# A change to a kernel

A Trainium2 kernel in Tile for eight cores. Each change is traced through the code before it is run; then its result is given, and at the end why.

## The inputs

From the reference program:

~~~python
D_MODEL = 1024
BATCH = 1
SEQ = 256
DEPTH = 2
RET_HEADS = 4
RET_QK_DIM = D_MODEL // RET_HEADS
RET_V_DIM = 2 * RET_QK_DIM
RET_QK_TOTAL = RET_HEADS * RET_QK_DIM
RET_V_TOTAL = RET_HEADS * RET_V_DIM
RET_IN_COLS = 2 * RET_QK_TOTAL + 2 * RET_V_TOTAL
RET_CHUNK = 128
ROPE_BASE = 10000.0
CONV_WIDTH = 3
D_FF = 7 * D_MODEL // 2
N_EXPERTS = 8
TOP_K = 2
NORM_EPS = 1e-6
kernel_name = "hybrid_retention_shortconv_moe"
_drawn_inputs = setup_float32
def setup_float32(seed: int = 0) -> dict:
    key = jax.random.key(0)
    ks = jax.random.split(key, 24)
    def w(k, shape, fan_in):
        return jax.random.normal(k, shape, jnp.float32) * (fan_in ** -0.5)
    def gain(k):
        return 1.0 + 0.02 * jax.random.normal(k, (D_MODEL,), jnp.float32)
    return {
        "x": jax.random.normal(ks[0], (BATCH, SEQ, D_MODEL), jnp.float32),
        "norm_mix0": gain(ks[1]),
        "ret_w_in": w(ks[2], (D_MODEL, RET_IN_COLS), D_MODEL),
        "ret_w_out": w(ks[3], (RET_V_TOTAL, D_MODEL), RET_V_TOTAL),
        "norm_ffn0": gain(ks[4]),
        "ffn_w_gate": w(ks[5], (D_MODEL, D_FF), D_MODEL),
        "ffn_w_up": w(ks[6], (D_MODEL, D_FF), D_MODEL),
        "ffn_w_down": w(ks[7], (D_FF, D_MODEL), D_FF),
        "norm_mix1": gain(ks[8]),
        "conv_w_in": w(ks[9], (D_MODEL, 3 * D_MODEL), D_MODEL),
        "conv_w": w(ks[10], (CONV_WIDTH, D_MODEL), CONV_WIDTH),
        "conv_w_out": w(ks[11], (D_MODEL, D_MODEL), D_MODEL),
        "norm_ffn1": gain(ks[12]),
        "moe_router": w(ks[13], (D_MODEL, N_EXPERTS), D_MODEL),
        "moe_w_gate": w(ks[14], (N_EXPERTS, D_MODEL, D_FF), D_MODEL),
        "moe_w_up": w(ks[15], (N_EXPERTS, D_MODEL, D_FF), D_MODEL),
        "moe_w_down": w(ks[16], (N_EXPERTS, D_FF, D_MODEL), D_FF),
        "norm_final": gain(ks[17]),
    }
def setup_float32(seed=0):
    import zlib
    import numpy as np
    out = dict(_drawn_inputs(seed))
    spreads = {}
    factors = {}
    for name, (base, spread) in spreads.items():
        noise = np.random.default_rng([zlib.crc32(name.encode()), seed]).standard_normal(out[name].shape)
        drawn = base * np.exp(spread * noise) if base else spread * noise
        out[name] = __import__('jax').numpy.asarray(drawn.astype(out[name].dtype))
    for name, factor in factors.items():
        out[name] = (out[name] * factor).astype(out[name].dtype)
    return out
def setup_inputs():
    return {k: jnp.asarray(v).astype(jnp.bfloat16) for k, v in setup_float32(0).items()}
~~~

## The kernel

This version passes the check below. Parts that the changes do not touch are left out, as marked.

~~~python
import numpy as np
import ml_dtypes
from concourse import mybir
import concourse.bass as bass
BF = mybir.dt.bfloat16
HF = mybir.dt.float16
F32 = mybir.dt.float32
I32 = mybir.dt.int32
U32 = mybir.dt.uint32
ALU = mybir.AluOpType
ACT = mybir.ActivationFunctionType
AX = mybir.AxisListType
CORES = ("core_a", "core_b", "hbm")
EPS = 1e-6
SYNC = mybir.DependencyInfo(mybir.DependencyClass.Sync, mybir.DependencyReason.DATA)
D = 1024
FF = 3584
def input_shard_spec():
    return {
        "ret_w_out": (CORES, None),
        "norm_ffn0": (CORES,),
        "ffn_w_gate": (None, CORES),
# ... lines 23 to 32 left out
def _tables():
    d = 256
    inv = 10000.0 ** (-np.arange(0, d, 2, dtype=np.float64) / d)
    ang = inv[:, None] * np.arange(256, dtype=np.float64)[None, :]
    rope = np.concatenate([np.cos(ang), np.sin(ang)], axis=1)
    lg = np.log(1.0 - 2.0 ** (-5.0 - np.arange(4, dtype=np.float64)))
    diff = np.arange(256)[None, :] - np.arange(128)[:, None]
    dec = np.where(diff[None] >= 0, np.exp(np.maximum(diff, 0)[None] * lg[:, None, None]), 0.0) / 16.0
    dec = np.repeat(dec, 2, axis=0).reshape(8 * 128, 256)
    hot = np.zeros((8, 128, 16), np.float32)
    for r in range(8):
        hot[r, :, r] = 1.0
        hot[r, :, 8] = r
    sel = np.zeros((8, 8, 128), np.float32)
    for r in range(8):
        h = r // 2
        sel[r, 2 * h:2 * h + 2] = 1.0 / 512
    bf = ml_dtypes.bfloat16
    return rope.astype(bf), dec.astype(bf), hot.reshape(8 * 128, 16), sel.reshape(64, 128).astype(bf)
def kernel(tc, ins, outs):
    nc = tc.nc
    tabs = [nc.inline_tensor(t, name=f"tab{i}") for i, t in enumerate(_tables())]
    with tc.sbuf_pool(name="persist", bufs=1) as P, tc.sbuf_pool(name="big", bufs=1) as BP:
        bufs = [
            P.tile([128, 2, 8, 128], BF, name="rX"),
            P.tile([128, 2, 8, 128], BF, name="gX"),
            P.tile([128, 8, 2, 128], BF, name="h3all"),
            P.tile([8, 256], BF, name="ssr"),
            P.tile([8, 256], F32, name="ss1"),
            P.tile([8, 256], F32, name="ss2"),
            P.tile([128, 8, 18], F32, name="lgr"),
        ]
        with tc.collective(replica_groups=[list(range(8))], shared_outs=[t[:] for t in bufs], sems=26) as cc:
            with tc.manual_schedule():
                _body(tc, ins, outs[0], cc, P, BP, bufs, tabs)
def _body(tc, ins, out, cc, P, BP, bufs, tabs):
    nc = tc.nc
    V, S, G, T, Y = nc.vector, nc.scalar, nc.gpsimd, nc.tensor, nc.sync
    x = ins["x"]
    sems = list(cc.sems)
    rX, gX, h3all, ssr, ss1, ss2, lgr = bufs
    rope_d, dec_d, hot_d, sel_d = tabs
    def quarters(t):
        v = t[:].rearrange("p a b c -> p (a b c)")
        return [v[:, q * 512:(q + 1) * 512].rearrange("p (r f) -> p r f", r=8) for q in range(4)]
    mr, fin = quarters(rX), quarters(gX)
    WGU = 16384
    E0 = 7 * WGU
    R4, R5, R6 = 4 * WGU, 5 * WGU, 6 * WGU
    place = {
        "wq": E0, "wro": E0 + 16384, "wfg": E0 + 20480, "wfd": E0 + 34816, "wci": E0 + 43008, "wco": E0 + 49152,
        "t1": R6, "t2": R6 + 2048, "gt": R6 + 4096, "sg": R6 + 6144, "qk": R6 + 8192, "diag": R6 + 10240,
        "rb0": R6 + 11264, "mask": R6 + 12288, "junk": R6 + 13312, "dec2": R6 + 15360,
        "x_sb": R5, "xT": R5 + 4096, "v": R5 + 8192, "osq": R5 + 9216, "aT": R5 + 10240, "orb": R5 + 11264,
        "rope": R5 + 12288, "dec": R5 + 13312, "sT": R5 + 13824, "orow": R5 + 14592, "xo": R5 + 15104,
        "tg": E0 + 1024, "ts": E0 + 3072, "hh": E0 + 5120, "h1g": E0, "rb1": E0 + 8192,
        "r2": E0 + 9216, "cg": E0 + 10240, "u": E0 + 11264, "yv": E0 + 12320, "yb": E0 + 13344, "yT": E0 + 14368,
        "h3s": E0 + 14880, "lgs": E0 + 15392,
        "xg": E0 + 7168, "xTo": E0 + 13344, "gfr": E0 + 47104, "hT": E0, "wd0": E0 + 16384, "wd1": E0 + 30720, "wd2": 0, "wd3": WGU, "hgf": E0 + 45056, "yt": E0 + 49152,
    }
    def sb(shape, dt, name, bufs=1, tag=None):
        if name in place:
            return BP.tile(shape, dt, name=name, offset=place[name], tag=name, bufs=bufs)
        return P.tile(shape, dt, name=name, tag=tag or name, bufs=bufs)
    def xch(dst, src, **kw):
        sem = sems.pop(0)
        inc = cc.remote_dma_broadcast_einops(dst, src, remote_sem=sem, **kw)
        cc.wait_inc(sem, inc, acquire=[dst])
    def a2a(dst, src):
        xch(dst, src, rearrange="R P S F -> S P R F")
    def ag(dst, src):
        xch(dst, src, repeat="R p f -> S p R f")
    def ag_rows(dst, src):
        xch(dst, src, repeat="R p f -> S (R p) f")
    WINDOW = 6
    queue = []
    def ld(dst, src):
        i = Y.dma_start(out=dst, in_=src)
        if len(queue) >= WINDOW:
            tc.add_manual_dep(i.ins, queue[-WINDOW].name, SYNC, reason="bounded prefetch queue")
        queue.append(i.ins)
    x_src = x[0].rearrange("(h p) d -> p h d", p=128)
    x_sb = sb([128, 2, 1024], BF, "x_sb")
    gl0 = sb([8, 128], BF, "gl0")
    gl = sb([13, 128], BF, "gl")
    for h in range(2):
        Y.dma_start(out=x_sb[:, h, :], in_=x_src[:, h, :])
    S.dma_start(out=gl0[:], in_=ins["norm_mix0"].rearrange("(k p) -> k p", p=128))
    S.dma_start(out=gl[0:8, :], in_=ins["norm_ffn1"].rearrange("(k p) -> k p", p=128))
    S.dma_start(out=gl[8:9, :], in_=ins["norm_ffn0"].rearrange("(o d) -> o d", o=1))
    S.dma_start(out=gl[9:10, :], in_=ins["norm_mix1"].rearrange("(o d) -> o d", o=1))
    S.dma_start(out=gl[10:13, :], in_=ins["conv_w"][:, :])
    pid = Y.partition_id()
    hd = pid // 2
    wq = sb([128, 8, 1024], BF, "wq")
    win = ins["ret_w_in"].rearrange("(k p) c -> p k c", p=128)
    rope = sb([128, 2, 256], BF, "rope")
    dec = sb([128, 256], BF, "dec")
    sel = sb([8, 128], BF, "sel")
    xo = sb([128, 2, 128], BF, "xo")
    wro = sb([128, 2, 1024], BF, "wro")
    wfg = sb([128, 8, 896], BF, "wfg")
    wfd = sb([112, 4, 1024], BF, "wfd")
    wci = sb([128, 8, 384], BF, "wci")
    wco = sb([128, 1024], BF, "wco")
    rtr = sb([128, 8], BF, "rtr")
    hot = sb([128, 16], F32, "hot")
    offs = [1024 + hd * 256, hd * 256, 2048 + pid * 256, 4096 + pid * 256]
    for j, o in enumerate(offs):
        for kh in range(2):
# ... lines 143 to 145 left out
        if j == 1:
            Y.dma_start(out=dec[:], in_=dec_d[bass.ds(pid * 128, 128), :])
    for e in range(2):
        Y.dma_start(out=wro[:, e, :], in_=ins["ret_w_out"][e * 128:(e + 1) * 128, :])
    Y.dma_start(out=sel[:], in_=sel_d[bass.ds(pid * 8, 8), :])
    Y.dma_start(out=xo[:], in_=x_src[:, :, bass.ds(pid * 128, 128)])
    gsrc = ins["ffn_w_gate"].rearrange("(k p) c -> p k c", p=128)
    usrc = ins["ffn_w_up"].rearrange("(k p) c -> p k c", p=128)
    for k in range(8):
        ld(wfg[:, k, 0:448], gsrc[:, k, :])
        ld(wfg[:, k, 448:896], usrc[:, k, :])
    for kk in range(4):
        for j in range(2):
            ld(wfd[:, kk, j * 512:(j + 1) * 512], ins["ffn_w_down"][kk * 112:(kk + 1) * 112, j * 512:(j + 1) * 512])
    wcs = ins["conv_w_in"].rearrange("(k p) c -> p k c", p=128)
    for j in (1, 2, 0):
        for kh in range(4):
            ld(wci[:, kh * 2:kh * 2 + 2, j * 128:(j + 1) * 128], wcs[:, kh * 2:kh * 2 + 2, bass.ds(j * 1024 + pid * 128, 128)])
    for e in range(2):
        ld(wco[:, e * 512:(e + 1) * 512], ins["conv_w_out"][:, e * 512:(e + 1) * 512])
    ld(rtr[:], ins["moe_router"][:, :])
    ld(hot[:], hot_d[bass.ds(pid * 128, 128), :])
    wgs = ins["moe_w_gate"][0].rearrange("(k p) f -> p k f", p=128)
    wus = ins["moe_w_up"][0].rearrange("(k p) f -> p k f", p=128)
    wgu = []
    def load_gu(c):
        t = BP.tile([128, 8, 2, 512], BF, name=f"wgu{c}", offset=c * WGU, tag=f"wgu{c}")
        wgu.append(t)
        for k in range(8):
            ld(t[:, k, 0, :], wgs[:, k, c * 512:(c + 1) * 512])
            ld(t[:, k, 1, :], wus[:, k, c * 512:(c + 1) * 512])
    for c in range(5):
        load_gu(c)
    ident = sb([128, 128], BF, "ident")
    identf = sb([128, 128], F32, "identf")
    ident8 = sb([128, 128], BF, "ident8")
    upper = sb([128, 128], BF, "upper")
    ones = sb([128, 128], BF, "ones")
    onesf = sb([128, 128], F32, "onesf")
# ... lines 185 to 190 left out
    G.affine_select(out=identf[:], in_=identf[:], compare_op=ALU.not_equal, fill=1.0, base=0, pattern=[[-1, 128]], channel_multiplier=1)
    V.tensor_copy(ident[:], identf[:])
    V.memset(epst[:], EPS)
    V.memset(onesf[:], 1.0)
    V.memset(ones[:], 1.0)
    V.memset(onesd[:], 1.0 / D)
    G.memset(upper[:], 0.0)
    G.affine_select(out=upper[:], in_=upper[:], compare_op=ALU.is_ge, fill=1.0, base=0, pattern=[[-1, 128]], channel_multiplier=1)
    G.iota(iota[:], pattern=[[1, 256]], base=0, channel_multiplier=0, allow_small_or_imprecise_dtypes=True)
    G.tensor_scalar(ident8[:], identf[:], 0.125, None, op0=ALU.mult)
    scr = sb([128, 1], F32, "scr")
    def rsqrt(o, i, scale=1.0):
        S.activation(o, i, ACT.Abs_reciprocal_sqrt, scale=scale, bias=epst[:])
    def preload(f):
        S.activation(scr[:], epst[:], f)
    xTo = sb([128, 256], F32, "xTo")
    xg = sb([128, 256], F32, "xg")
    h1T = sb([128, 256], F32, "h1T")
    h2T = sb([128, 256], F32, "h2T")
    h3T = sb([128, 256], F32, "h3T")
    hg = sb([128, 256], BF, "hg")
    sqT = sb([128, 256], F32, "sqT")
    ssrow = sb([1, 256], F32, "ssrow")
    rbc = sb([128, 256], F32, "rbc")
    gfin = sb([128, 1024], BF, "gfin")
    g8 = sb([128, 24], F32, "g8")
    rtg = sb([128, 8], F32, "rtg")
    with tc.psum_pool(name="pw", bufs=1) as PW:
        psa = tc.psum_pool(name="psa", bufs=7)
        PS = psa.__enter__()
        wt = PW.tile([128, 512], F32, name="wt")
        def ps():
            return PS.tile([128, 512], F32, name="ps", tag="ps")
        def psb():
            return PS.tile([128, 1024], BF, name="psb", tag="ps")
        def warm(n):
            for _ in range(n):
                T.matmul(wt[:], zer[:, 0:128], zer[:], start=True, stop=True)
# ... lines 229 to 231 left out
        ssq = sb([128, 2], F32, "ssq")
        rt = sb([128, 2], F32, "rt")
        rt2 = sb([128, 2], F32, "rt2")
        junk = sb([128, 1024], BF, "junk")
        xT = sb([128, 8, 256], BF, "xT")
        pts = [psb(), psb()]
        def xtr(h):
            for k in range(8):
                T.transpose(pts[k // 4][:, (k % 4) * 256 + h * 128:(k % 4) * 256 + h * 128 + 128], x_sb[:, h, k * 128:(k + 1) * 128], ident[:])
        xtr(0)
        S.activation(junk[:], x_sb[:, 0, :], ACT.Square, accum_out=ssq[:, 0:1])
        pg = psb()
        T.transpose(pg[:, 0:8], gl0[:], ident[0:8, 0:8])
        V.tensor_copy(g8[:, 0:8], pg[:, 0:8])
        xtr(1)
        for k in range(8):
# ... lines 248 to 250 left out
            else:
                V.tensor_scalar(xT[:, k, :], src, g8[:, k:k + 1], None, op0=ALU.mult)
        S.activation(junk[:], x_sb[:, 1, :], ACT.Square, accum_out=ssq[:, 1:2])
        rsqrt(rt[:], ssq[:], 1.0 / D)
        preload(ACT.Silu)
        diag = sb([128, 256], F32, "diag")
        G.tensor_tensor(rt2[:], rt[:], rt[:], op=ALU.mult)
        for h in range(2):
            G.tensor_scalar(diag[:, h * 128:(h + 1) * 128], identf[:], rt[:, h:h + 1], None, op0=ALU.mult)
        def proj(col, pdst, c0):
            for k in range(8):
                T.matmul(pdst[:, c0:c0 + 256], wq[:, k, col:col + 128], xT[:, k, :], start=(k == 0), stop=(k == 7))
        qk = sb([128, 2, 2, 256], BF, "qk")
        t1 = sb([128, 2, 256], F32, "t1")
        t2 = sb([128, 2, 256], F32, "t2")
        cos = rope[:, 0:1, :].to_broadcast([128, 2, 256])
        sin = rope[:, 1:2, :].to_broadcast([128, 2, 256])
        rb0 = sb([128, 256], F32, "rb0")
        mask = sb([128, 256], F32, "mask")
        dec2 = sb([128, 128], F32, "dec2")
        for w in range(2):
# ... lines 272 to 277 left out
            V.tensor_tensor(qk[:, w, 0, :], t1[:, 0, :], t2[:, 1, :], op=ALU.subtract)
            V.tensor_tensor(qk[:, w, 1, :], t1[:, 1, :], t2[:, 0, :], op=ALU.add)
        v = sb([128, 2, 256], BF, "v")
        pv_ = ps()
        for h in range(2):
            for k in range(8):
                T.matmul(pv_[:, h * 256:(h + 1) * 256], xT[:, k, h * 128:(h + 1) * 128], wq[:, k, 512:768], start=(k == 0), stop=(k == 7))
        S.copy(v[:], pv_[:].rearrange("p (a b) -> p a b", a=2))
        pr = ps()
        T.matmul(pr[:, 0:256], onesf[:], diag[:], start=True, stop=True)
        S.copy(rb0[:], pr[:, 0:256])
        G.tensor_tensor(mask[:], dec[:], rb0[:], op=ALU.mult)
        G.tensor_tensor(dec2[:], dec[:, 0:128], rb0[:, 128:256], op=ALU.mult)
        pS = ps()
        for dt in range(2):
            T.matmul(pS[:, 0:256], qk[:, 0, dt, 0:128], qk[:, 1, dt, :], start=(dt == 0), stop=(dt == 1))
        for dt in range(2):
            T.matmul(pS[:, 256:384], qk[:, 0, dt, 128:256], qk[:, 1, dt, 128:256], start=(dt == 0), stop=(dt == 1))
        sT = sb([128, 384], BF, "sT")
        V.scalar_tensor_tensor(sT[:, 0:256], pS[:, 0:256], rt2[:, 0:1], mask[:], op0=ALU.mult, op1=ALU.mult)
        V.scalar_tensor_tensor(sT[:, 256:384], pS[:, 256:384], rt2[:, 1:2], dec2[:], op0=ALU.mult, op1=ALU.mult)
        pgt = ps()
        for dt in range(2):
            proj(768 + dt * 128, pgt, dt * 256)
        gt = sb([128, 2, 256], F32, "gt")
        sg = sb([128, 2, 256], F32, "sg")
        V.tensor_tensor(gt[:], pgt[:].rearrange("p (a b) -> p a b", a=2), rb0[:].unsqueeze(1).to_broadcast([128, 2, 256]), op=ALU.mult)
        S.activation(sg[:], gt[:], ACT.Silu)
# ... lines 306 to 309 left out
        H = [slice(0, 128), slice(128, 256)]
# ... lines 311 to 327 left out
        sgo = sb([128, 2, 8, 128], BF, "sgo", tag="b4")
        orb = sb([128, 256], F32, "orb")
        def banks():
            return [ps(), ps()]
        def col(pp_, r):
            return pp_[r // 4][:, (r % 4) * 128:(r % 4 + 1) * 128]
        def v4(t):
            return t[:].rearrange("p (a b) -> p a b", a=4)
        def bc(t, h, n, parts=128):
            return t[0:parts, H[h]].unsqueeze(1).to_broadcast([parts, n, 128])
        pyo = []
# ... lines 339 to 344 left out
        ptx = psb()
# ... lines 346 to 350 left out
        S.activation(xg[:], ptx[:, 0:256], ACT.Copy, scale=g8[:, 16:17])
# ... lines 352 to 358 left out
        for c in range(5, 7):
            load_gu(c)
        warm(5)
        def psum8(h):
            p = ps()
            for r in range(8):
                T.matmul(p[:, 0:128], ident[:], rX[:, h, r, :], start=(r == 0), stop=(r == 7))
            return p
        def ssum(hT_, dst_ss, h):
            S.activation(sqT[:, H[h]], hT_[:, H[h]], ACT.Square)
            p = ps()
            T.matmul(p[0:1, 0:128], onesf[:, 0:1], sqT[:, H[h]], start=True, stop=True)
            S.copy(ssrow[:, H[h]], p[0:1, 0:128])
            ag_rows(dst_ss[:, H[h]], ssrow[:, H[h]])
        def rstd(dst, ss, h):
            p2 = ps()
            T.matmul(p2[:, 0:128], onesd[:], ss[:, H[h]], start=True, stop=True)
            rsqrt(dst[:, H[h]], p2[:, 0:128])
        def res1(h):
            p = psum8(h)
            V.scalar_tensor_tensor(hg[:, H[h]], p[:, 0:128], g8[:, 16:17], xg[:, H[h]], op0=ALU.mult, op1=ALU.add)
            ag(gX[:, h], hg[:, H[h]])
            V.tensor_tensor(h1T[:, H[h]], p[:, 0:128], xTo[:, H[h]], op=ALU.add)
        h1g = sb([128, 256], F32, "h1g")
# ... lines 383 to 386 left out
        V.tensor_scalar(h1g[:], h1T[:], g8[:, 17:18], None, op0=ALU.mult)
        warm(3)
        hh = sb([112, 2, 4, 128], HF, "hh")
        tgs = {}
        def gu(h, mm):
            pgu = ps()
            for j in range(2):
                m = mm * 2 + j
                for w in range(2):
                    c = w * 448 + m * 112
                    for k in range(8):
                        T.matmul(pgu[0:112, (j * 2 + w) * 128:(j * 2 + w + 1) * 128], wfg[:, k, c:c + 112], gX[:, h, k, :],
                                 start=(k == 0), stop=(k == 7))
            tgs[h, mm] = pgu[0:112, :].rearrange("p (j w f) -> p j w f", j=2, w=2)
        def act(h, mm):
            pv4 = tgs[h, mm]
            tg = sb([112, 2, 128], F32, "tg", bufs=2)
            ts_ = sb([112, 2, 128], F32, "ts", bufs=2)
            V.tensor_tensor(tg[:], pv4[:, :, 0, :], bc(rbc, h, 2, 112), op=ALU.mult)
            S.activation(ts_[:], tg[:], ACT.Silu)
            V.tensor_tensor(hh[:, h, mm * 2:mm * 2 + 2, :], ts_[:], pv4[:, :, 1, :], op=ALU.mult)
        sg2 = sb([128, 2, 8, 128], BF, "sg2", tag="b4")
        def evac8(dst, py):
            S.copy(dst[:, 0:4, :], v4(py[0]))
            V.tensor_copy(dst[:, 4:8, :], v4(py[1]))
        def down(h):
            py = banks()
            for r in range(8):
                for k in range(4):
                    T.matmul(col(py, r), wfd[:, k, r * 128:(r + 1) * 128], hh[:, h, k, :], start=(k == 0), stop=(k == 3))
            evac8(sg2[:, h], py)
            a2a(rX[:, h], sg2[:, h])
        def res2(h):
            p = psum8(h)
            V.tensor_tensor(h2T[:, H[h]], p[:, 0:128], rbc[:, H[h]], op=ALU.mult)
            V.scalar_tensor_tensor(hg[:, H[h]], h2T[:, H[h]], g8[:, 17:18], h1g[:, H[h]], op0=ALU.mult, op1=ALU.add)
            ag(gX[:, h], hg[:, H[h]])
            V.tensor_tensor(h2T[:, H[h]], h2T[:, H[h]], h1T[:, H[h]], op=ALU.add)
        gu(0, 0)
        rstd(rbc, ss1, 0)
        rstd(rbc, ss1, 1)
        preload(ACT.Silu)
        act(0, 0)
        gu(0, 1)
# ... lines 431 to 440 left out
        rb1 = sb([128, 256], F32, "rb1")
# ... lines 442 to 446 left out
        yT = sb([128, 256], BF, "yT")
        G.memset(u[:, 0:2], 0.0)
        sg3 = sb([128, 2, 8, 128], BF, "sg3", tag="b4")
        def conv_in(h):
            pc = ps()
            for j in (1, 2, 0):
                for k in range(8):
                    T.matmul(pc[:, j * 128:(j + 1) * 128], wci[:, k, j * 128:(j + 1) * 128], gX[:, h, k, :], start=(k == 0), stop=(k == 7))
            return pc
        def conv_mid(h, pc):
            hs = H[h]
            b0 = h * 128
            V.tensor_tensor(r2[:, hs], rb1[:, hs], rb1[:, hs], op=ALU.mult)
            V.tensor_tensor(cg[:, hs], pc[:, 128:256], r2[:, hs], op=ALU.mult)
            V.tensor_tensor(u[:, b0 + 2:b0 + 130], cg[:, hs], pc[:, 256:384], op=ALU.mult)
            V.tensor_scalar(yv[:, hs], u[:, b0 + 2:b0 + 130], g8[:, 20:21], None, op0=ALU.mult)
            V.scalar_tensor_tensor(yv[:, hs], u[:, b0 + 1:b0 + 129], g8[:, 19:20], yv[:, hs], op0=ALU.mult, op1=ALU.add)
            V.scalar_tensor_tensor(yv[:, hs], u[:, b0:b0 + 128], g8[:, 18:19], yv[:, hs], op0=ALU.mult, op1=ALU.add)
            V.tensor_tensor(yb[:, hs], pc[:, 0:128], rb1[:, hs], op=ALU.mult)
            V.tensor_tensor(yT[:, hs], yv[:, hs], yb[:, hs], op=ALU.mult)
        def conv_out(h):
            py = banks()
            for r in range(8):
                T.matmul(col(py, r), wco[:, r * 128:(r + 1) * 128], yT[:, H[h]], start=True, stop=True)
            evac8(sg3[:, h], py)
            a2a(rX[:, h], sg3[:, h])
        pcA = conv_in(0)
        rstd(rb1, ss2, 0)
# ... lines 475 to 480 left out
        rstd(rb1, ss2, 1)
# ... lines 482 to 509 left out
        psa.__exit__(None, None, None)
        psb_ = tc.psum_pool(name="psb", bufs=1, reuse_waits="tile")
        PB = psb_.__enter__()
        def ps():
            return PB.tile([128, 512], F32, name="ps", tag="ps", bufs=2)
        def psb():
            return PB.tile([128, 1024], BF, name="psb", tag="ps", bufs=2)
        dd = [PB.tile([128, 512], F32, name=f"dd{i}") for i in range(5)]
        for t in dd:
            T.matmul(t[:], zer[:, 0:128], zer[:], start=True, stop=True)
        warm(6)
        lg = sb([128, 18], F32, "lg")
# ... lines 522 to 545 left out
        pos = sb([128, 2], F32, "pos")
# ... lines 547 to 558 left out
        def dyn(ap):
            return ap.shape_from_register(sr)
# ... lines 561 to 573 left out
        wd = [sb([128, 28, 256], BF, f"wd{q}") for q in range(2)]
        hT = sb([128, 28, 256], BF, "hT")
        wds = ins["moe_w_down"][0].rearrange("(k p) d -> p k d", p=128)
        def load_wd(q):
            for k2 in range(14):
                ld(wd[q][:, k2 * 2:k2 * 2 + 2, :], wds[:, k2 * 2:k2 * 2 + 2, q * 256:(q + 1) * 256])
        gfr = sb([1, 1024], BF, "gfr")
        Y.dma_start(out=gfr[:], in_=ins["norm_final"].rearrange("(o d) -> o d", o=1))
# ... lines 582 to 626 left out
        hgf = sb([128, 2, 1024], BF, "hgf")
        sqs = sb([128, 2, 4], F32, "sqs")
        jk = sb([128, 256], BF, "jk")
        def reduce_gather(q):
            h4 = sb([128, 64], BF, "h4", bufs=2)
            with nc.allow_low_precision(reason="bf16 hidden state"):
                V.tensor_reduce(h4[:], mr[q].rearrange("p r f -> p f r"), axis=AX.X, op=ALU.add)
            ag(fin[q], h4[:])
        def post(q, eng):
            fv = fin[q].rearrange("p r (h j) -> p h r j", h=2)
            for h in range(2):
                S.activation(jk[:].rearrange("p (r j) -> p r j", r=8), fv[:, h], ACT.Square, accum_out=sqs[:, h, q:q + 1])
                eng.tensor_tensor(hgf[:, h, q * 256:(q + 1) * 256].rearrange("p (r j) -> p r j", r=8), fv[:, h],
                                  gfin[:, q * 256:(q + 1) * 256].rearrange("p (r j) -> p r j", r=8), op=ALU.mult)
        snds = {}
        def down_mm(q, ks):
            pyy = dd[3:5] if q % 2 else dd[0:2]
            for k in ks:
                for dt in range(2):
                    T.matmul(dyn(pyy[dt][:, 0:256]), wd[q][:, k, dt * 128:(dt + 1) * 128],
                             dyn(hT[:, k, :]), start=(k == 0), stop=(k == 27))
        def down_evac(q):
            pyy = dd[3:5] if q % 2 else dd[0:2]
            yt = sb([128, 2, 256], BF, "yt", bufs=2)
            S.copy(yt[:, 0, :], pyy[0][:, 0:256])
            V.tensor_copy(yt[:, 1, :], pyy[1][:, 0:256])
            return yt
        def turn(yt):
            pt = psb()
            for st in range(2):
                for dt in range(2):
                    T.transpose(pt[:, st * 256 + dt * 128:st * 256 + dt * 128 + 128], yt[:, dt, st * 128:(st + 1) * 128], ident[:])
            y = sb([128, 2, 256], BF, "y", bufs=2)
            V.tensor_copy(y[:, 0, :], pt[:, 0:256])
            S.copy(y[:, 1, :], pt[:, 256:512])
            return y
        def scatter(q, y):
            snd = sb([128, 8, 64], BF, "snd", bufs=2)
            po = ps()
            for h in range(2):
                T.matmul(po[:, h * 256:(h + 1) * 256], ident8[:], h3all[:, 2 * q:2 * q + 2, h, :], start=True, stop=False)
                for st in range(2):
                    T.matmul(po[:, h * 256:(h + 1) * 256], gs[:, st, h * 128:(h + 1) * 128], y[:, st, :], start=False, stop=(st == 1))
            sv = snd[:].rearrange("p s (h j) -> p s h j", h=2)
            for h in range(2):
                src = po[:, h * 256:(h + 1) * 256].rearrange("p (s j) -> p s j", s=8)
                if h:
                    S.copy(sv[:, :, h, :], src)
                else:
                    V.tensor_copy(sv[:, :, h, :], src)
            a2a(mr[q], snd[:])
        down_mm(0, range(28))
        yt = down_evac(0)
        for q in range(1, 4):
# ... lines 681 to 684 left out
            down_mm(q, range(20, 28))
            yt = down_evac(q)
# ... lines 687 to 690 left out
        scatter(3, turn(yt))
# ... lines 692 to 696 left out
        sf = sb([128, 2], F32, "sf")
        V.tensor_reduce(sf[:], sqs[:], axis=AX.X, op=ALU.add)
        rsqrt(sf[:], sf[:], 1.0 / D)
        V.tensor_scalar(hgf[:, 0, :], hgf[:, 0, :], sf[:, 0:1], None, op0=ALU.mult)
        Y.dma_start(out=out[0, 0:128, :], in_=hgf[:, 0, :])
        V.tensor_scalar(hgf[:, 1, :], hgf[:, 1, :], sf[:, 1:2], None, op0=ALU.mult)
        S.dma_start(out=out[0, 128:256, :], in_=hgf[:, 1, :])
        psb_.__exit__(None, None, None)
~~~

## The check

Each version is built for the chip and then run in the instruction-level simulator with its race detector on. The run must end, and the outputs must be finite and agree with the reference within bounds. A version can fail by a data race, a semaphore race, a deadlock, NaN or inf, wrong values, a read of memory that it has not written, or a refusal by the build. The simulator fills memory that was never written with NaN and refuses most reads of bytes that still belong to an earlier tile. Tile gives a tile its slot at its first write; tiles of one tag take their slots in the order in which the code first writes them, while other ready work may be reordered; a deadlock over slots is found when the kernel is built.

## Change 1, to the kernel above

~~~diff
--- before.py
+++ after.py
@@ -37,7 +37,7 @@
     rope = np.concatenate([np.cos(ang), np.sin(ang)], axis=1)
     lg = np.log(1.0 - 2.0 ** (-5.0 - np.arange(4, dtype=np.float64)))
     diff = np.arange(256)[None, :] - np.arange(128)[:, None]
-    dec = np.where(diff[None] >= 0, np.exp(np.maximum(diff, 0)[None] * lg[:, None, None]), 0.0) / 16.0
+    dec = np.where(diff[None] >= 0, np.exp(np.maximum(diff, 0)[None] * lg[:, None, None]), 0.0)
     dec = np.repeat(dec, 2, axis=0).reshape(8 * 128, 256)
     hot = np.zeros((8, 128, 16), np.float32)
     for r in range(8):
@@ -48,14 +48,14 @@
         h = r // 2
         sel[r, 2 * h:2 * h + 2] = 1.0 / 512
     bf = ml_dtypes.bfloat16
-    return rope.astype(bf), dec.astype(bf), hot.reshape(8 * 128, 16), sel.reshape(64, 128).astype(bf)
+    return rope.astype(np.float16), dec.astype(np.float16), hot.reshape(8 * 128, 16), sel.reshape(64, 128).astype(bf)
 def kernel(tc, ins, outs):
     nc = tc.nc
     tabs = [nc.inline_tensor(t, name=f"tab{i}") for i, t in enumerate(_tables())]
     with tc.sbuf_pool(name="persist", bufs=1) as P, tc.sbuf_pool(name="big", bufs=1) as BP:
         bufs = [
-            P.tile([128, 2, 8, 128], BF, name="rX"),
-            P.tile([128, 2, 8, 128], BF, name="gX"),
+            P.tile([128, 2, 8, 128], HF, name="rX"),
+            P.tile([128, 2, 8, 128], HF, name="gX"),
             P.tile([128, 8, 2, 128], BF, name="h3all"),
             P.tile([8, 256], BF, name="ssr"),
             P.tile([8, 256], F32, name="ss1"),
@@ -73,7 +73,7 @@
     rX, gX, h3all, ssr, ss1, ss2, lgr = bufs
     rope_d, dec_d, hot_d, sel_d = tabs
     def quarters(t):
-        v = t[:].rearrange("p a b c -> p (a b c)")
+        v = t[:].rearrange("p a b c -> p (a b c)").bitcast(BF)
         return [v[:, q * 512:(q + 1) * 512].rearrange("p (r f) -> p r f", r=8) for q in range(4)]
     mr, fin = quarters(rX), quarters(gX)
     WGU = 16384
@@ -81,14 +81,14 @@
     R4, R5, R6 = 4 * WGU, 5 * WGU, 6 * WGU
     place = {
         "wq": E0, "wro": E0 + 16384, "wfg": E0 + 20480, "wfd": E0 + 34816, "wci": E0 + 43008, "wco": E0 + 49152,
-        "t1": R6, "t2": R6 + 2048, "gt": R6 + 4096, "sg": R6 + 6144, "qk": R6 + 8192, "diag": R6 + 10240,
-        "rb0": R6 + 11264, "mask": R6 + 12288, "junk": R6 + 13312, "dec2": R6 + 15360,
+        "t1": R6, "t2": R6 + 2048, "xn": R4, "sg": R6 + 6144, "qk": R6 + 8192, "diag": R6 + 10240,
+        "junk": R6 + 13312,
         "x_sb": R5, "xT": R5 + 4096, "v": R5 + 8192, "osq": R5 + 9216, "aT": R5 + 10240, "orb": R5 + 11264,
         "rope": R5 + 12288, "dec": R5 + 13312, "sT": R5 + 13824, "orow": R5 + 14592, "xo": R5 + 15104,
-        "tg": E0 + 1024, "ts": E0 + 3072, "hh": E0 + 5120, "h1g": E0, "rb1": E0 + 8192,
+        "tg": E0 + 1024, "ts": E0 + 3072, "hh": E0 + 5120, "rg1": E0, "inv1": E0 + 7168, "rb1": E0 + 8192,
         "r2": E0 + 9216, "cg": E0 + 10240, "u": E0 + 11264, "yv": E0 + 12320, "yb": E0 + 13344, "yT": E0 + 14368,
         "h3s": E0 + 14880, "lgs": E0 + 15392,
-        "xg": E0 + 7168, "xTo": E0 + 13344, "gfr": E0 + 47104, "hT": E0, "wd0": E0 + 16384, "wd1": E0 + 30720, "wd2": 0, "wd3": WGU, "hgf": E0 + 45056, "yt": E0 + 49152,
+        "xTo": E0 + 13344, "rg0": R6 + 4096, "inv0": R6 + 5120, "f1": R6 + 12288, "rtmp": E0 + 15488, "gfr": E0 + 47104, "hT": E0, "wd0": E0 + 16384, "wd1": E0 + 30720, "wd2": 0, "wd3": WGU, "hgf": E0 + 45056, "yt": E0 + 49152,
     }
     def sb(shape, dt, name, bufs=1, tag=None):
         if name in place:
@@ -104,12 +104,11 @@
         xch(dst, src, repeat="R p f -> S p R f")
     def ag_rows(dst, src):
         xch(dst, src, repeat="R p f -> S (R p) f")
-    WINDOW = 6
     queue = []
-    def ld(dst, src):
+    def ld(dst, src, w=6):
         i = Y.dma_start(out=dst, in_=src)
-        if len(queue) >= WINDOW:
-            tc.add_manual_dep(i.ins, queue[-WINDOW].name, SYNC, reason="bounded prefetch queue")
+        if len(queue) >= w:
+            tc.add_manual_dep(i.ins, queue[-w].name, SYNC, reason="bounded prefetch queue")
         queue.append(i.ins)
     x_src = x[0].rearrange("(h p) d -> p h d", p=128)
     x_sb = sb([128, 2, 1024], BF, "x_sb")
@@ -122,15 +121,16 @@
     S.dma_start(out=gl[8:9, :], in_=ins["norm_ffn0"].rearrange("(o d) -> o d", o=1))
     S.dma_start(out=gl[9:10, :], in_=ins["norm_mix1"].rearrange("(o d) -> o d", o=1))
     S.dma_start(out=gl[10:13, :], in_=ins["conv_w"][:, :])
+    wro = sb([128, 2, 1024], BF, "wro")
+    Y.dma_start(out=wro[:, 0, :], in_=ins["ret_w_out"][0:128, :])
     pid = Y.partition_id()
     hd = pid // 2
     wq = sb([128, 8, 1024], BF, "wq")
     win = ins["ret_w_in"].rearrange("(k p) c -> p k c", p=128)
-    rope = sb([128, 2, 256], BF, "rope")
-    dec = sb([128, 256], BF, "dec")
+    rope = sb([128, 2, 256], HF, "rope")
+    dec = sb([128, 256], HF, "dec")
     sel = sb([8, 128], BF, "sel")
     xo = sb([128, 2, 128], BF, "xo")
-    wro = sb([128, 2, 1024], BF, "wro")
     wfg = sb([128, 8, 896], BF, "wfg")
     wfd = sb([112, 4, 1024], BF, "wfd")
     wci = sb([128, 8, 384], BF, "wci")
@@ -145,24 +145,22 @@
             Y.dma_start(out=rope[:], in_=rope_d[:, :].rearrange("p (a b) -> p a b", a=2))
         if j == 1:
             Y.dma_start(out=dec[:], in_=dec_d[bass.ds(pid * 128, 128), :])
-    for e in range(2):
-        Y.dma_start(out=wro[:, e, :], in_=ins["ret_w_out"][e * 128:(e + 1) * 128, :])
+    Y.dma_start(out=wro[:, 1, :], in_=ins["ret_w_out"][128:256, :])
     Y.dma_start(out=sel[:], in_=sel_d[bass.ds(pid * 8, 8), :])
     Y.dma_start(out=xo[:], in_=x_src[:, :, bass.ds(pid * 128, 128)])
     gsrc = ins["ffn_w_gate"].rearrange("(k p) c -> p k c", p=128)
     usrc = ins["ffn_w_up"].rearrange("(k p) c -> p k c", p=128)
-    for k in range(8):
-        ld(wfg[:, k, 0:448], gsrc[:, k, :])
-        ld(wfg[:, k, 448:896], usrc[:, k, :])
+    for k in range(0, 8, 2):
+        ld(wfg[:, k:k + 2, 0:448], gsrc[:, k:k + 2, :], 4)
+        ld(wfg[:, k:k + 2, 448:896], usrc[:, k:k + 2, :], 4)
     for kk in range(4):
-        for j in range(2):
-            ld(wfd[:, kk, j * 512:(j + 1) * 512], ins["ffn_w_down"][kk * 112:(kk + 1) * 112, j * 512:(j + 1) * 512])
+        ld(wfd[:, kk, :], ins["ffn_w_down"][kk * 112:(kk + 1) * 112, :], 4)
     wcs = ins["conv_w_in"].rearrange("(k p) c -> p k c", p=128)
     for j in (1, 2, 0):
-        for kh in range(4):
-            ld(wci[:, kh * 2:kh * 2 + 2, j * 128:(j + 1) * 128], wcs[:, kh * 2:kh * 2 + 2, bass.ds(j * 1024 + pid * 128, 128)])
+        for kh in range(2):
+            ld(wci[:, kh * 4:kh * 4 + 4, j * 128:(j + 1) * 128], wcs[:, kh * 4:kh * 4 + 4, bass.ds(j * 1024 + pid * 128, 128)], 4)
     for e in range(2):
-        ld(wco[:, e * 512:(e + 1) * 512], ins["conv_w_out"][:, e * 512:(e + 1) * 512])
+        ld(wco[:, e * 512:(e + 1) * 512], ins["conv_w_out"][:, e * 512:(e + 1) * 512], 4)
     ld(rtr[:], ins["moe_router"][:, :])
     ld(hot[:], hot_d[bass.ds(pid * 128, 128), :])
     wgs = ins["moe_w_gate"][0].rearrange("(k p) f -> p k f", p=128)
@@ -174,10 +172,11 @@
         for k in range(8):
             ld(t[:, k, 0, :], wgs[:, k, c * 512:(c + 1) * 512])
             ld(t[:, k, 1, :], wus[:, k, c * 512:(c + 1) * 512])
-    for c in range(5):
+    for c in range(4):
         load_gu(c)
     ident = sb([128, 128], BF, "ident")
     identf = sb([128, 128], F32, "identf")
+    identh = sb([128, 128], HF, "identh")
     ident8 = sb([128, 128], BF, "ident8")
     upper = sb([128, 128], BF, "upper")
     ones = sb([128, 128], BF, "ones")
@@ -190,6 +189,7 @@
     G.memset(identf[:], 0.0)
     G.affine_select(out=identf[:], in_=identf[:], compare_op=ALU.not_equal, fill=1.0, base=0, pattern=[[-1, 128]], channel_multiplier=1)
     V.tensor_copy(ident[:], identf[:])
+    V.tensor_copy(identh[:], identf[:])
     V.memset(epst[:], EPS)
     V.memset(onesf[:], 1.0)
     V.memset(ones[:], 1.0)
@@ -204,11 +204,10 @@
     def preload(f):
         S.activation(scr[:], epst[:], f)
     xTo = sb([128, 256], F32, "xTo")
-    xg = sb([128, 256], F32, "xg")
     h1T = sb([128, 256], F32, "h1T")
     h2T = sb([128, 256], F32, "h2T")
     h3T = sb([128, 256], F32, "h3T")
-    hg = sb([128, 256], BF, "hg")
+    hg = sb([128, 256], HF, "hg")
     sqT = sb([128, 256], F32, "sqT")
     ssrow = sb([1, 256], F32, "ssrow")
     rbc = sb([128, 256], F32, "rbc")
@@ -231,43 +230,45 @@
             T.matmul(t[:], zer[:, 0:128], zer[:], start=True, stop=True)
         ssq = sb([128, 2], F32, "ssq")
         rt = sb([128, 2], F32, "rt")
-        rt2 = sb([128, 2], F32, "rt2")
+        inv = sb([128, 2], F32, "inv")
         junk = sb([128, 1024], BF, "junk")
-        xT = sb([128, 8, 256], BF, "xT")
-        pts = [psb(), psb()]
-        def xtr(h):
+        xn = sb([128, 2, 1024], HF, "xn")
+        xT = sb([128, 8, 256], HF, "xT")
+        def psh():
+            return PS.tile([128, 1024], HF, name="psh", tag="ps")
+        preload(ACT.Abs_reciprocal_sqrt)
+        pts = [psh(), psh()]
+        for h in range(2):
+            S.activation(junk[:], x_sb[:, h, :], ACT.Square, accum_out=ssq[:, h:h + 1])
+            rsqrt(rt[:, h:h + 1], ssq[:, h:h + 1], 1.0 / D)
+            V.tensor_scalar(xn[:, h, :], x_sb[:, h, :], rt[:, h:h + 1], None, op0=ALU.mult)
             for k in range(8):
-                T.transpose(pts[k // 4][:, (k % 4) * 256 + h * 128:(k % 4) * 256 + h * 128 + 128], x_sb[:, h, k * 128:(k + 1) * 128], ident[:])
-        xtr(0)
-        S.activation(junk[:], x_sb[:, 0, :], ACT.Square, accum_out=ssq[:, 0:1])
-        pg = psb()
-        T.transpose(pg[:, 0:8], gl0[:], ident[0:8, 0:8])
-        V.tensor_copy(g8[:, 0:8], pg[:, 0:8])
-        xtr(1)
+                T.transpose(pts[k // 4][:, (k % 4) * 256 + h * 128:(k % 4) * 256 + h * 128 + 128], xn[:, h, k * 128:(k + 1) * 128], identh[:])
+            if h == 0:
+                pg = psb()
+                T.transpose(pg[:, 0:8], gl0[:], ident[0:8, 0:8])
+                V.tensor_copy(g8[:, 0:8], pg[:, 0:8])
+        preload(ACT.Silu)
         for k in range(8):
             src = pts[k // 4][:, (k % 4) * 256:(k % 4 + 1) * 256]
             if k % 2:
                 S.activation(xT[:, k, :], src, ACT.Copy, scale=g8[:, k:k + 1])
             else:
                 V.tensor_scalar(xT[:, k, :], src, g8[:, k:k + 1], None, op0=ALU.mult)
-        S.activation(junk[:], x_sb[:, 1, :], ACT.Square, accum_out=ssq[:, 1:2])
-        rsqrt(rt[:], ssq[:], 1.0 / D)
-        preload(ACT.Silu)
-        diag = sb([128, 256], F32, "diag")
-        G.tensor_tensor(rt2[:], rt[:], rt[:], op=ALU.mult)
-        for h in range(2):
-            G.tensor_scalar(diag[:, h * 128:(h + 1) * 128], identf[:], rt[:, h:h + 1], None, op0=ALU.mult)
+        diag = sb([128, 2, 256], F32, "diag")
+        G.tensor_scalar(inv[:], ssq[:], 1.0 / D, EPS, op0=ALU.mult, op1=ALU.add)
+        G.tensor_tensor(inv[:], inv[:], rt[:], op=ALU.mult)
+        for h in range(2):
+            G.tensor_scalar(diag[:, 0, h * 128:(h + 1) * 128], identf[:], rt[:, h:h + 1], None, op0=ALU.mult)
+            G.tensor_scalar(diag[:, 1, h * 128:(h + 1) * 128], identf[:], inv[:, h:h + 1], None, op0=ALU.mult)
         def proj(col, pdst, c0):
             for k in range(8):
                 T.matmul(pdst[:, c0:c0 + 256], wq[:, k, col:col + 128], xT[:, k, :], start=(k == 0), stop=(k == 7))
-        qk = sb([128, 2, 2, 256], BF, "qk")
+        qk = sb([128, 2, 2, 256], HF, "qk")
         t1 = sb([128, 2, 256], F32, "t1")
         t2 = sb([128, 2, 256], F32, "t2")
         cos = rope[:, 0:1, :].to_broadcast([128, 2, 256])
         sin = rope[:, 1:2, :].to_broadcast([128, 2, 256])
-        rb0 = sb([128, 256], F32, "rb0")
-        mask = sb([128, 256], F32, "mask")
-        dec2 = sb([128, 128], F32, "dec2")
         for w in range(2):
             pq = ps()
             for dt in range(2):
@@ -277,32 +278,25 @@
             V.tensor_tensor(t2[:], pv, sin, op=ALU.mult)
             V.tensor_tensor(qk[:, w, 0, :], t1[:, 0, :], t2[:, 1, :], op=ALU.subtract)
             V.tensor_tensor(qk[:, w, 1, :], t1[:, 1, :], t2[:, 0, :], op=ALU.add)
-        v = sb([128, 2, 256], BF, "v")
+        v = sb([128, 2, 256], HF, "v")
         pv_ = ps()
         for h in range(2):
             for k in range(8):
                 T.matmul(pv_[:, h * 256:(h + 1) * 256], xT[:, k, h * 128:(h + 1) * 128], wq[:, k, 512:768], start=(k == 0), stop=(k == 7))
         S.copy(v[:], pv_[:].rearrange("p (a b) -> p a b", a=2))
-        pr = ps()
-        T.matmul(pr[:, 0:256], onesf[:], diag[:], start=True, stop=True)
-        S.copy(rb0[:], pr[:, 0:256])
-        G.tensor_tensor(mask[:], dec[:], rb0[:], op=ALU.mult)
-        G.tensor_tensor(dec2[:], dec[:, 0:128], rb0[:, 128:256], op=ALU.mult)
         pS = ps()
         for dt in range(2):
             T.matmul(pS[:, 0:256], qk[:, 0, dt, 0:128], qk[:, 1, dt, :], start=(dt == 0), stop=(dt == 1))
         for dt in range(2):
             T.matmul(pS[:, 256:384], qk[:, 0, dt, 128:256], qk[:, 1, dt, 128:256], start=(dt == 0), stop=(dt == 1))
-        sT = sb([128, 384], BF, "sT")
-        V.scalar_tensor_tensor(sT[:, 0:256], pS[:, 0:256], rt2[:, 0:1], mask[:], op0=ALU.mult, op1=ALU.mult)
-        V.scalar_tensor_tensor(sT[:, 256:384], pS[:, 256:384], rt2[:, 1:2], dec2[:], op0=ALU.mult, op1=ALU.mult)
+        sT = sb([128, 384], HF, "sT")
+        V.scalar_tensor_tensor(sT[:, 0:256], pS[:, 0:256], 1.0 / 16, dec[:], op0=ALU.mult, op1=ALU.mult)
+        V.scalar_tensor_tensor(sT[:, 256:384], pS[:, 256:384], 1.0 / 16, dec[:, 0:128], op0=ALU.mult, op1=ALU.mult)
         pgt = ps()
         for dt in range(2):
             proj(768 + dt * 128, pgt, dt * 256)
-        gt = sb([128, 2, 256], F32, "gt")
         sg = sb([128, 2, 256], F32, "sg")
-        V.tensor_tensor(gt[:], pgt[:].rearrange("p (a b) -> p a b", a=2), rb0[:].unsqueeze(1).to_broadcast([128, 2, 256]), op=ALU.mult)
-        S.activation(sg[:], gt[:], ACT.Silu)
+        S.activation(sg[:], pgt[:].rearrange("p (a b) -> p a b", a=2), ACT.Silu)
         osq = sb([128, 2, 256], BF, "osq")
         aT = sb([128, 2, 256], HF, "aT")
         orow = sb([1, 256], BF, "orow")
@@ -325,7 +319,7 @@
             T.matmul(pss[0:1, 0:256], ones[:, 0:1], osq[:, e, :], start=(e == 0), stop=(e == 1))
         V.tensor_copy(orow[:], pss[0:1, 0:256])
         ag_rows(ssr[:], orow[:])
-        sgo = sb([128, 2, 8, 128], BF, "sgo", tag="b4")
+        sgo = sb([128, 2, 8, 128], HF, "sgo", tag="b4")
         orb = sb([128, 256], F32, "orb")
         def banks():
             return [ps(), ps()]
@@ -348,7 +342,12 @@
         T.transpose(ptx[:, 256:269], gl[:], ident[0:13, 0:13])
         V.tensor_copy(g8[:, 8:21], ptx[:, 256:269])
         S.copy(xTo[:], ptx[:, 0:256])
-        S.activation(xg[:], ptx[:, 0:256], ACT.Copy, scale=g8[:, 16:17])
+        pr = ps()
+        T.matmul(pr[:], onesf[:], diag[:].rearrange("p a b -> p (a b)"), start=True, stop=True)
+        rg0 = sb([128, 256], F32, "rg0")
+        inv0 = sb([128, 256], F32, "inv0")
+        S.activation(rg0[:], pr[:, 0:256], ACT.Copy, scale=g8[:, 16:17])
+        S.copy(inv0[:], pr[:, 256:512])
         prb = ps()
         T.matmul(prb[:, 0:256], sel[:], ssr[:], start=True, stop=True)
         rsqrt(orb[:], prb[:, 0:256])
@@ -356,13 +355,13 @@
             for b in range(2):
                 V.tensor_tensor(sgo[:, h, b * 4:b * 4 + 4, :], v4(pyo[h][b]), bc(orb, h, 4), op=ALU.mult)
             a2a(rX[:, h], sgo[:, h])
-        for c in range(5, 7):
+        for c in range(4, 7):
             load_gu(c)
         warm(5)
         def psum8(h):
             p = ps()
             for r in range(8):
-                T.matmul(p[:, 0:128], ident[:], rX[:, h, r, :], start=(r == 0), stop=(r == 7))
+                T.matmul(p[:, 0:128], identh[:], rX[:, h, r, :], start=(r == 0), stop=(r == 7))
             return p
         def ssum(hT_, dst_ss, h):
             S.activation(sqT[:, H[h]], hT_[:, H[h]], ACT.Square)
@@ -370,21 +369,25 @@
             T.matmul(p[0:1, 0:128], onesf[:, 0:1], sqT[:, H[h]], start=True, stop=True)
             S.copy(ssrow[:, H[h]], p[0:1, 0:128])
             ag_rows(dst_ss[:, H[h]], ssrow[:, H[h]])
-        def rstd(dst, ss, h):
+        def rstd(ss, h, scale, prev, r=None):
             p2 = ps()
             T.matmul(p2[:, 0:128], onesd[:], ss[:, H[h]], start=True, stop=True)
-            rsqrt(dst[:, H[h]], p2[:, 0:128])
+            rr = r if r is not None else sb([128, 256], F32, "rtmp")
+            rsqrt(rr[:, H[h]], p2[:, 0:128])
+            V.tensor_tensor(scale[:, H[h]], rr[:, H[h]], prev[:, H[h]], op=ALU.mult)
+            return p2
         def res1(h):
             p = psum8(h)
-            V.scalar_tensor_tensor(hg[:, H[h]], p[:, 0:128], g8[:, 16:17], xg[:, H[h]], op0=ALU.mult, op1=ALU.add)
+            V.tensor_tensor(h1T[:, H[h]], p[:, 0:128], xTo[:, H[h]], op=ALU.add)
+            V.tensor_tensor(hg[:, H[h]], h1T[:, H[h]], rg0[:, H[h]], op=ALU.mult)
             ag(gX[:, h], hg[:, H[h]])
-            V.tensor_tensor(h1T[:, H[h]], p[:, 0:128], xTo[:, H[h]], op=ALU.add)
-        h1g = sb([128, 256], F32, "h1g")
+        rg1 = sb([128, 256], F32, "rg1")
+        inv1 = sb([128, 256], F32, "inv1")
+        f1 = sb([128, 256], F32, "f1")
         res1(0)
         res1(1)
         ssum(h1T, ss1, 0)
         ssum(h1T, ss1, 1)
-        V.tensor_scalar(h1g[:], h1T[:], g8[:, 17:18], None, op0=ALU.mult)
         warm(3)
         hh = sb([112, 2, 4, 128], HF, "hh")
         tgs = {}
@@ -400,12 +403,12 @@
             tgs[h, mm] = pgu[0:112, :].rearrange("p (j w f) -> p j w f", j=2, w=2)
         def act(h, mm):
             pv4 = tgs[h, mm]
-            tg = sb([112, 2, 128], F32, "tg", bufs=2)
+            tg = sb([112, 2, 2, 128], F32, "tg")
             ts_ = sb([112, 2, 128], F32, "ts", bufs=2)
-            V.tensor_tensor(tg[:], pv4[:, :, 0, :], bc(rbc, h, 2, 112), op=ALU.mult)
-            S.activation(ts_[:], tg[:], ACT.Silu)
-            V.tensor_tensor(hh[:, h, mm * 2:mm * 2 + 2, :], ts_[:], pv4[:, :, 1, :], op=ALU.mult)
-        sg2 = sb([128, 2, 8, 128], BF, "sg2", tag="b4")
+            V.tensor_tensor(tg[:].rearrange("p j w f -> p (j w) f"), pv4.rearrange("p j w f -> p (j w) f"), bc(f1, h, 4, 112), op=ALU.mult)
+            S.activation(ts_[:], tg[:, :, 0, :], ACT.Silu)
+            V.tensor_tensor(hh[:, h, mm * 2:mm * 2 + 2, :], ts_[:], tg[:, :, 1, :], op=ALU.mult)
+        sg2 = sb([128, 2, 8, 128], HF, "sg2", tag="b4")
         def evac8(dst, py):
             S.copy(dst[:, 0:4, :], v4(py[0]))
             V.tensor_copy(dst[:, 4:8, :], v4(py[1]))
@@ -418,15 +421,16 @@
             a2a(rX[:, h], sg2[:, h])
         def res2(h):
             p = psum8(h)
-            V.tensor_tensor(h2T[:, H[h]], p[:, 0:128], rbc[:, H[h]], op=ALU.mult)
-            V.scalar_tensor_tensor(hg[:, H[h]], h2T[:, H[h]], g8[:, 17:18], h1g[:, H[h]], op0=ALU.mult, op1=ALU.add)
+            V.tensor_tensor(h2T[:, H[h]], p[:, 0:128], h1T[:, H[h]], op=ALU.add)
+            V.tensor_tensor(hg[:, H[h]], h2T[:, H[h]], rg1[:, H[h]], op=ALU.mult)
             ag(gX[:, h], hg[:, H[h]])
-            V.tensor_tensor(h2T[:, H[h]], h2T[:, H[h]], h1T[:, H[h]], op=ALU.add)
         gu(0, 0)
-        rstd(rbc, ss1, 0)
-        rstd(rbc, ss1, 1)
+        p2s = [rstd(ss1, h, f1, inv0, rbc) for h in range(2)]
         preload(ACT.Silu)
         act(0, 0)
+        for h in range(2):
+            V.scalar_tensor_tensor(inv1[:, H[h]], p2s[h][:, 0:128], EPS, rbc[:, H[h]], op0=ALU.add, op1=ALU.mult)
+        V.tensor_scalar(rg1[:], rbc[:], g8[:, 17:18], None, op0=ALU.mult)
         gu(0, 1)
         act(0, 1)
         gu(1, 0)
@@ -444,9 +448,9 @@
         u = sb([128, 258], F32, "u")
         yv = sb([128, 256], F32, "yv")
         yb = sb([128, 256], F32, "yb")
-        yT = sb([128, 256], BF, "yT")
+        yT = sb([128, 256], HF, "yT")
         G.memset(u[:, 0:2], 0.0)
-        sg3 = sb([128, 2, 8, 128], BF, "sg3", tag="b4")
+        sg3 = sb([128, 2, 8, 128], HF, "sg3", tag="b4")
         def conv_in(h):
             pc = ps()
             for j in (1, 2, 0):
@@ -471,14 +475,14 @@
             evac8(sg3[:, h], py)
             a2a(rX[:, h], sg3[:, h])
         pcA = conv_in(0)
-        rstd(rb1, ss2, 0)
+        rstd(ss2, 0, rb1, inv1)
         conv_mid(0, pcA)
         res2(1)
         conv_out(0)
         ssum(h2T, ss2, 1)
         warm(4)
         pcB = conv_in(1)
-        rstd(rb1, ss2, 1)
+        rstd(ss2, 1, rb1, inv1)
         conv_mid(1, pcB)
         warm(4)
         conv_out(1)
@@ -517,7 +521,6 @@
         dd = [PB.tile([128, 512], F32, name=f"dd{i}") for i in range(5)]
         for t in dd:
             T.matmul(t[:], zer[:, 0:128], zer[:], start=True, stop=True)
-        warm(6)
         lg = sb([128, 18], F32, "lg")
         V.tensor_reduce(lg[:], lgr[:].rearrange("p r c -> p c r"), axis=AX.X, op=ALU.add)
         lgv = lg[:].rearrange("p (h c) -> p h c", h=2)
@@ -543,6 +546,7 @@
         T.matmul(pp[:, 4:5], ones[:], mkb[:, 1:2], start=False, stop=True, skip_group_check=True)
         T.matmul(pp[:, 0:2], upper[:], mkb[:], start=True, stop=False, skip_group_check=True)
         T.matmul(pp[:, 1:2], ones[:], mkb[:, 0:1], start=False, stop=True, skip_group_check=True)
+        warm(2)
         pos = sb([128, 2], F32, "pos")
         cnt = sb([128, 1], I32, "cnt")
         mrs = sb([128, 2], F32, "mrs")
@@ -571,6 +575,7 @@
                     S.activation(xs[:, k, :], px[:, j * 256:(j + 1) * 256], ACT.Copy, scale=g8[:, 8 + k:9 + k])
                 else:
                     V.tensor_scalar(xs[:, k, :], px[:, j * 256:(j + 1) * 256], g8[:, 8 + k:9 + k], None, op0=ALU.mult)
+        warm(4)
         wd = [sb([128, 28, 256], BF, f"wd{q}") for q in range(2)]
         hT = sb([128, 28, 256], BF, "hT")
         wds = ins["moe_w_down"][0].rearrange("(k p) d -> p k d", p=128)
@@ -682,12 +687,12 @@
             y = turn(yt)
             down_mm(q, range(10, 20))
             scatter(q - 1, y)
-            down_mm(q, range(20, 28))
-            yt = down_evac(q)
             if q >= 2:
                 reduce_gather(q - 2)
             if q >= 3:
                 post(q - 3, V)
+            down_mm(q, range(20, 28))
+            yt = down_evac(q)
         scatter(3, turn(yt))
         reduce_gather(2)
         post(1, V)
@@ -697,8 +702,9 @@
         sf = sb([128, 2], F32, "sf")
         V.tensor_reduce(sf[:], sqs[:], axis=AX.X, op=ALU.add)
         rsqrt(sf[:], sf[:], 1.0 / D)
-        V.tensor_scalar(hgf[:, 0, :], hgf[:, 0, :], sf[:, 0:1], None, op0=ALU.mult)
-        Y.dma_start(out=out[0, 0:128, :], in_=hgf[:, 0, :])
-        V.tensor_scalar(hgf[:, 1, :], hgf[:, 1, :], sf[:, 1:2], None, op0=ALU.mult)
-        S.dma_start(out=out[0, 128:256, :], in_=hgf[:, 1, :])
+        for h in range(2):
+            for j in range(2):
+                js = slice(j * 512, (j + 1) * 512)
+                V.tensor_scalar(hgf[:, h, js], hgf[:, h, js], sf[:, h:h + 1], None, op0=ALU.mult)
+                (Y if j == 0 else S).dma_start(out=out[0, h * 128:(h + 1) * 128, js], in_=hgf[:, h, js])
         psb_.__exit__(None, None, None)
~~~

### Trace

1. Hunks in order.
 - Tables: `dec` loses /16; rope and dec become fp16.
 - `rX`, `gX` become HF; `quarters` bitcasts them to BF.
 - `place`: `gt`, `rb0`, `mask`, `dec2`, `h1g`, `xg` leave; `xn`, `rg0`, `inv0`, `f1`, `rg1`, `inv1`, `rtmp` enter.
 - `ld` gets a window argument; weight loads are regrouped; `wro` row 0 moves up.
 - `load_gu(4)` moves behind the retention block; `identh` is added.
 - Retention normalizes x first and carries fp16 `xT`, `qk`, `v`, `sT`.
 - `pr` now broadcasts rt and its inverse into `rg0`, `inv0`.
 - `rstd`, `res1`, `res2`, `act` are rewritten; exchange sources become HF.
 - Warm matmuls move; `reduce_gather` and `post` move up; the final store splits in four.

2. Tables and loads. `dec` loses 1/16 and both `sT` lines now multiply by `1.0 / 16`. The fp16 tables land in HF tiles, so no DMA casts, which the Trainium skill would forbid on this queue. `wfg` k=0,2,4,6 takes two slabs each; `wci` kh=0,1 covers slabs 0-3 and 4-7; `wfd` writes all 1024 columns. `wro` rows 0 and 1 are both written. `queue[-w]` is indexed only when the list has w entries. Every former byte is still written.

3. Bytes of the early regions. `xn` is 2*1024*2 = 4096 B at R4. If `load_gu(4)` preceded it, that weight tile would own R4; the loop now stops at c=3 and c=4 follows the last `xn` read. In R6: `t1` 0-2048, `t2` 2048-4096, `rg0` 4096-5120, `inv0` 5120-6144, `sg` 6144-8192, `qk` 8192-10240, `diag` (now 2048 B) 10240-12288, `f1` 12288-13312, `junk` 13312-15360. None overlap each other.

4. But `wgu6` covers all of R6, and `load_gu(6)` stands before `res1` and `act`. Do `rg0`, `inv0`, `f1` close a cycle with it? `rg0` and `inv0` are written before the loads, so `wgu6` must wait for their last reads, `res1(1)` and `rstd(ss1, 1, ...)`. `f1` is first written after the loads in the text, by `V.tensor_tensor(scale[:, H[h]], rr[:, H[h]], prev[:, H[h]])` with h=0. Had `wgu6` the slot then, `f1` would wait for the expert matmuls, which depend on `f1`: a deadlock.
 At that moment, however, `inv0` is still to be read by h=0 and then h=1, so `wgu6` cannot have got its slot. A slot is given at the first write, the tags differ, and ready work on other engines may go ahead of the blocked loads. `f1` therefore finds its bytes free once `junk`'s neighbours are done, and `wgu6` follows the last `act(1, 1)` read. The cycle stays open provided the exchanges are not issued behind those loads on the sync queue; the printed lines do not show which queue they use. This remains the main risk.

5. Bytes in E0 after `wq`: `rg1` 0-1024, `tg` 2*2*128*4 = 2048 at 1024-3072, two `ts` 3072-5120, `hh` 5120-7168, `inv1` 7168-8192, `rb1` 8192-9216. `lgs` starts at 15392; if it has the 18 floats that `lgr` suggests, it ends at 15464, under `rtmp` at 15488-16512. `rtmp` crosses 128 B into the old `wro` and the later `wd0`: `wro` is finished before the feed-forward, and `wd0` is loaded later in code than the last conv `rstd`. `tg` with one slot only serializes successive `act` calls, whose readers never depend on the next `tg`.

6. Retention arithmetic. `xn` = x*rt and the copy to `xT` applies the gain, so q, k, v and gate are already normalized. The old factors `rt2` (k and v rows) and `rb0` (query columns, gate) therefore drop out together. fp16 holds normalized values of order one. Both halves of each `pts` bank are transposed before the copies read them; fp16 in, fp16 out through `identh`, matching the skill's rule that transposes write the input dtype. `pg` is a third slot of seven.

7. Engine legality. `inv` and `diag` on GpSimd touch SBUF only. The Silu now reads PSUM on ScalarE, permitted. The VectorE operations with PSUM have one PSUM tensor input each: `act` uses `pv4` with `f1`, the `inv1` line uses `p2s[h]` with `rbc`. The fp16/bf16 matmul pairing is of 16-bit operands; the passing version's `hh` (HF) against `wfd` (BF) shows the builder accepts that pair.

8. `pr`: 512 fp32 columns fill exactly one bank. Slots around it: `pyo` 4, `ptx` 1, `pr` 1, `prb` 1, total 7 of 7; `pr` is read at once by two ScalarE copies. In the feed-forward, `gu(0,0)` holds one and `p2s` two, read by `inv1` before `gu(0, 1)`. No slot cycle.

9. Scale algebra. inv = (ssq/D + eps)*rt = 1/rt. `hg` = h1*rt*g, so the gate/up result times `f1` = r1/rt gives r1. Both w halves are scaled by `bc(f1, h, 4, 112)` over (j w), shape [112,4,128]. Down output needs no further rstd, and `res2` drops its `rbc` factor. `inv1` = (mean+eps)*rbc = 1/r1, `rg1` = r1*gain, `rb1` = r2/r1: conv gets r2 once. `rbc` is fully written by the two `rstd` calls before `rg1`. `rtmp` is written and read half by half.

10. Exchange buffers: HF sources go to HF `rX`/`gX`; `quarters` views the same 2-byte elements as BF for `snd` and `h4`. `psum8` uses `identh`. No `xch` is added or removed in the printed lines, so semaphores keep their count.

11. Tail. `reduce_gather(q-2)` at q=2 waits only for quarter 0, scattered by every core at q=1; `post(0)` at q=3 needs gathers from q=2. No core waits on its own later work. The last `matmul` group still ends at k=27 before `down_evac`. Each output quadrant is scaled, then stored from the same slice. Warm matmuls write only `wt`, a bank of its own. Left-out lines 482-509 consume `h2T`, whose meaning is unchanged.

12. Weighing: no wrong factor, unwritten read or bank fault appears. The riskiest access is `f1` over `wgu6`; it closes because `inv0`, read by the very instruction that writes `f1`, holds that region. A slot deadlock is the leading alternative; the forecast is a pass.

Verdict before the run: it passes the check (chance of passing: 69 in 100).

### Result

The version deadlocked.

~~~text
concourse.bass_interp.DeadlockException: Deadlock detected!
Tile wgu6_559 (needed by I-560, InstDMACopy from kernel.py::109) is waiting for a slot of tag 'wgu6' (without tag= or offset=, a tile's tag is its name) of pool 'big' (bufs=1); live tiles on the bytes of that tag's free slots: inv0_511.
If tiles on the same bytes must be live at the same time, give one of them other bytes, for example with offset= or a larger ring window.
Core 0, ins I-561, InstDMACopy from kernel.py::109 deadlocked waiting for instruction I-560, InstDMACopy from kernel.py::109 to start in instruction I-561
Core 0, ins I-562, InstDMACopy from kernel.py::109 deadlocked waiting for instruction I-561, InstDMACopy from kernel.py::109 to start in instruction I-562
Core 0, ins I-568, InstDMACopy from kernel.py::109 deadlocked waiting for instruction I-562, InstDMACopy from kernels/tile
~~~

## Trying a fix

The message says that the DMA I-560, the first write of `wgu6`, waits for bytes on which `inv0_511` is live. `load_gu(6)` stands before `rstd(ss1, h, f1, inv0, rbc)`, whose last multiply reads `inv0` and writes `f1`. Both lie in R6, inside `wgu6`. Tile keeps first writes of overlapping placed tiles in program order, so `f1` waits for the last use of `wgu6`, while `wgu6` waits for the multiply that writes `f1`. Step 4 let `f1` go ahead; the order forbids that. The `place` entry of `f1` closes the cycle, so here `f1` leaves R6. `rg0` and `inv0` also make the load wait for later reads, so they move too. After the last `wq` matmul, E0 + 9216 to 12288 is idle until the conv tiles `r2`, `cg` and `u`. The tail of the message is cut.

~~~diff
--- before.py
+++ after.py
@@ -89,5 +89,5 @@
         "r2": E0 + 9216, "cg": E0 + 10240, "u": E0 + 11264, "yv": E0 + 12320, "yb": E0 + 13344, "yT": E0 + 14368,
         "h3s": E0 + 14880, "lgs": E0 + 15392,
-        "xTo": E0 + 13344, "rg0": R6 + 4096, "inv0": R6 + 5120, "f1": R6 + 12288, "rtmp": E0 + 15488, "gfr": E0 + 47104, "hT": E0, "wd0": E0 + 16384, "wd1": E0 + 30720, "wd2": 0, "wd3": WGU, "hgf": E0 + 45056, "yt": E0 + 49152,
+        "xTo": E0 + 13344, "rg0": E0 + 10240, "inv0": E0 + 11264, "f1": E0 + 9216, "rtmp": E0 + 15488, "gfr": E0 + 47104, "hT": E0, "wd0": E0 + 16384, "wd1": E0 + 30720, "wd2": 0, "wd3": WGU, "hgf": E0 + 45056, "yt": E0 + 49152,
     }
     def sb(shape, dt, name, bufs=1, tag=None):
~~~

With the patch `wgu6` waits only for retention tiles read before its loads, and `f1` waits only for `wq`. Each moved tile takes 1024 B and ends where the next begins. `r2`, `cg` and `u` are first written after the last reads of `f1`, `rg0` and `inv0`, so their waits point backwards. The risk is a second fault that the deadlock hid, such as an fp16 error bound or a PSUM slot in left-out lines; it weighs less than the cure. Chance of passing: 85 in 100.

The patched version passed the check.

The run confirms that the patched placement passes; the patched version was not run on a chip. It cures the fault and keeps every `load_gu` where the change put it. It gives up a little freedom: `rg0`, `inv0` and `f1` now wait for `wq`, and `r2`, `cg` and `u` wait for them. The message names `wgu6` and `inv0` but not `f1`; the part of `f1` follows from the code and the order of first writes. Moving `f1` alone would remove the cycle through `f1`; no run tested the three moves apart. That the last reads of `f1` stand before the conv tiles rests partly on left-out lines, where the later `act` calls are.

## Why change 1 failed

What decides the case is the rule for tiles placed by offset that overlap: the first writes keep program order across different tags, and each waits for the last use of the tiles written earlier on its bytes. Before the change, the printed small tiles in `R6` had both their first writes and their printed reads before `load_gu(6)`, while `xg` and `h1g`, which are read later, lay in `E0`.

On a chip. The build stops while the instructions are being ordered, so no program exists and nothing reaches a chip.

The trace in hindsight. Step 4 had the right tiles and drew the opposite conclusion. It said "The cycle stays open" because `inv0` keeps `wgu6` off its bytes, and step 12 rested its forecast on the same ground. A live `inv0` is precisely what stalls `wgu6`. Step 4 took different tags and "ready work on other engines" to mean that `f1` could overtake a tile earlier in the code on the same bytes. Such work may be reordered, but not past the first write of an overlapping placed tile.

The step's proviso about exchanges behind the loads on the sync queue is a separate matter: the cycle between `wgu6`, `inv0` and `f1` closes without it. Step 3 compares the small tiles in `R6` with each other, and rightly, but it leaves `wgu6` to step 4.

To carry over. When a change places new scratch tiles inside the bytes of a large prefetch tile, look for every read of them, and every first write of one, that stands after that prefetch in the code. A later read makes the prefetch wait, and a later first write waits for the last use of the prefetched tile. Such a wait only delays unless it closes a cycle, so follow each one round to its end; a tile still live there is no protection.
